# A change to a kernel

A Trainium2 kernel in Tile. Each change is traced through the code before it is run; then its result is given, and at the end why.

## The inputs

From the reference program:

~~~python
D_MODEL = 1024
BATCH = 1
SEQ = 512
DEPTH = 2
N_META = 16
MIX_WIDTH = D_MODEL
FOX_WIDTH = MIX_WIDTH // 2
RET_WIDTH = MIX_WIDTH - FOX_WIDTH
FOX_HEAD_DIM = 64
FOX_HEADS = FOX_WIDTH // FOX_HEAD_DIM
RET_HEADS = 4
RET_HEAD_DIM = RET_WIDTH // RET_HEADS
D_FF = -(-8 * D_MODEL // (3 * 256)) * 256
BLOCK_Q = 128
RET_CHUNK = 128
ROPE_BASE = 10000.0
EPS = 1e-6
FGATE_BIAS_MEAN = 3.0
RET_LOG_GAMMA = tuple(math.log(1.0 - 2.0 ** (-5 - h)) for h in range(RET_HEADS))
IN_SIZES = (FOX_WIDTH, FOX_WIDTH, FOX_WIDTH, FOX_HEADS, RET_WIDTH, RET_WIDTH, RET_WIDTH, RET_WIDTH)
IN_COLS = sum(IN_SIZES)
SPLIT_POINTS = tuple(int(v) for v in np.cumsum(IN_SIZES)[:-1])
kernel_name = "hymba_fox_retnet_hybrid"
_drawn_inputs = setup_inputs
def setup_inputs(seed: int = 0) -> dict:
    key = jax.random.key(seed)
    ks = jax.random.split(key, 12)
    f32 = jnp.float32
    x = jax.random.normal(ks[0], (BATCH, SEQ, D_MODEL), f32)
    meta_tokens = jax.random.normal(ks[1], (N_META, D_MODEL), f32)
    attn_norm = 1.0 + 0.02 * jax.random.normal(ks[2], (DEPTH, D_MODEL), f32)
    w_in = jax.random.normal(ks[3], (DEPTH, D_MODEL, IN_COLS), f32) * D_MODEL ** -0.5
    b_fgate = FGATE_BIAS_MEAN + 0.5 * jax.random.normal(ks[4], (DEPTH, FOX_HEADS), f32)
    ret_gn = 1.0 + 0.02 * jax.random.normal(ks[5], (DEPTH, RET_WIDTH), f32)
    w_out = jax.random.normal(ks[6], (DEPTH, MIX_WIDTH, D_MODEL), f32) * MIX_WIDTH ** -0.5
    ffn_norm = 1.0 + 0.02 * jax.random.normal(ks[7], (DEPTH, D_MODEL), f32)
    w_gate = jax.random.normal(ks[8], (DEPTH, D_MODEL, D_FF), f32) * D_MODEL ** -0.5
    w_up = jax.random.normal(ks[9], (DEPTH, D_MODEL, D_FF), f32) * D_MODEL ** -0.5
    w_down = jax.random.normal(ks[10], (DEPTH, D_FF, D_MODEL), f32) * D_FF ** -0.5
    final_norm = 1.0 + 0.02 * jax.random.normal(ks[11], (D_MODEL,), f32)
    return {"x": x, "meta_tokens": meta_tokens, "attn_norm": attn_norm, "w_in": w_in,
            "b_fgate": b_fgate, "ret_gn": ret_gn, "w_out": w_out, "ffn_norm": ffn_norm,
            "w_gate": w_gate, "w_up": w_up, "w_down": w_down, "final_norm": final_norm}
def setup_inputs(seed=0):
    import zlib
    import numpy as np
    out = dict(_drawn_inputs(seed))
    spreads = {}
    factors = {'ret_gn': 4.224, 'ffn_norm': 2.727, 'final_norm': 2.824}
    for name, (base, spread) in spreads.items():
        noise = np.random.default_rng([zlib.crc32(name.encode()), seed]).standard_normal(out[name].shape)
        drawn = base * np.exp(spread * noise) if base else spread * noise
        out[name] = __import__('jax').numpy.asarray(drawn.astype(out[name].dtype))
    for name, factor in factors.items():
        out[name] = (out[name] * factor).astype(out[name].dtype)
    return out
~~~

## The kernel

This version passes the check below.

~~~python
import math
from contextlib import ExitStack
import numpy as np
import concourse.bass as bass
import concourse.tile as tile
from concourse import mybir
from concourse._compat import with_exitstack
F32 = mybir.dt.float32
F32R = mybir.dt.float32r
AF = mybir.ActivationFunctionType
ALU = mybir.AluOpType
D = 1024
NK = D // 128
SEQ = 512
META = 16
T = SEQ + META
DEPTH = 2
FH = 8
FP = FH // 2
RH = 4
DFF = 2816
NF = DFF // 128
ROUNDS = ((0, 8), (8, 16), (16, 22))
EPS = 1e-6
NBLK = SEQ // 128
PAD = 128 - META
TP = PAD + T
GAMMA = tuple(1.0 - 2.0 ** (-5 - h) for h in range(RH))
NEG = -1.0e30
HALF = T // 2
@with_exitstack
def hybrid_kernel(ctx, tc, x_t, w_in, w_fl, w_out, w_gate, w_up, w_down, vecs, b_fg, rope, decay, mask, ident, out_t):
    nc = tc.nc
    const = ctx.enter_context(tc.tile_pool(name="const", bufs=1))
    state = ctx.enter_context(tc.tile_pool(name="state", bufs=1))
    wp = ctx.enter_context(tc.tile_pool(name="wp", bufs=2))
    att = ctx.enter_context(tc.tile_pool(name="att", bufs=1))
    tmp = ctx.enter_context(tc.tile_pool(name="tmp", bufs=2))
    psd = ctx.enter_context(tc.tile_pool(name="psd", bufs=2, space=bass.MemoryType.PSUM))
    psa = ctx.enter_context(tc.tile_pool(name="psa", bufs=4, space=bass.MemoryType.PSUM))
    h = [state.tile([128, T], F32, name=f"h{k}") for k in range(NK)]
    idt = const.tile([128, 128], F32, name="idt")
    nc.gpsimd.dma_start(idt, ident)
    msk = const.tile([128, 128], F32, name="msk")
    nc.gpsimd.dma_start(msk, mask)
    vec = const.tile([128, vecs.shape[1]], F32, name="vec")
    nc.sync.dma_start(vec, vecs)
    bfg = const.tile([FH, DEPTH], F32, name="bfg")
    nc.gpsimd.dma_start(bfg, b_fg)
    ones = const.tile([128, 128], F32R, name="ones")
    nc.vector.memset(ones.bitcast(F32), 1.0)
    epsc = const.tile([128, 1], F32, name="epsc")
    nc.vector.memset(epsc, EPS)
    onec = const.tile([128, 1], F32, name="onec")
    nc.vector.memset(onec, 1.0)
    p_tiles = [state.tile([128, TP], F32, name=f"p{i}") for i in range(4)]
    pm_tiles = [state.tile([META, 128], F32, name=f"pm{i}") for i in range(2)]
    vt_tiles = [state.tile([128, TP], F32, name=f"vt{i}") for i in range(1)]
    for t in vt_tiles + pm_tiles + p_tiles:
        nc.vector.memset(t, 0.0)
    rot = {"p": 0, "pm": 0, "vt": 0}
    def take(lst, key):
        t = lst[rot[key] % len(lst)]
        rot[key] += 1
        return t
    def sv(t, real, p0=0, p1=128):
        if real:
            return t[p0:p1, META:T]
        return t[p0:p1, 0:T].rearrange("p (a b) -> p a b", a=2)
    def pv(ps, real, p0=0, p1=128):
        if real:
            return ps[p0:p1, 0, 0:SEQ]
        return ps[p0:p1, :, 0:HALF]
    def pieces(real):
        if real:
            return [(META, T)]
        return [(0, HALF), (HALF, T)]
    def vcol(c):
        return vec[:, c:c + 1]
    def split(hi, lo, src):
        nc.scalar.copy(hi, src)
        nc.vector.tensor_sub(lo, src, hi.bitcast(F32))
    jobs = []
    def fetch(j):
        job = jobs[j]
        if "raw" not in job:
            n = job["src"].shape[1]
            job["raw"] = wp.tile([128, NK, 128], F32, name="raw", tag="raw", bufs=3)
            for c0 in range(0, n, 4 if j == 0 else n):
                c1 = min(n, c0 + (4 if j == 0 else n))
                nc.sync.dma_start(job["raw"][:, c0:c1], job["src"][:, c0:c1])
    def convert(j):
        if j >= len(jobs) or "w" in jobs[j]:
            return
        job = jobs[j]
        fetch(j)
        n = job["src"].shape[1]
        hi = wp.tile([128, NK, 128], F32R, name="whi", tag="whi")
        lo = wp.tile([128, NK, 128], F32R, name="wlo", tag="wlo")
        sub = nc.gpsimd.tensor_sub if job["pool"] else nc.vector.tensor_sub
        for c0 in range(0, n, 4):
            c1 = min(n, c0 + 4)
            nc.scalar.copy(hi[:, c0:c1], job["raw"][:, c0:c1])
            sub(lo[:, c0:c1], job["raw"][:, c0:c1], hi[:, c0:c1].bitcast(F32))
        job["w"] = (hi, lo)
    def dense_steps(src, parts, pool=False, banks=False):
        j = len(jobs)
        jobs.append({"src": src, "pool": pool})
        def chunk(k0, k, n, xs, cols, ps, done):
            def go():
                convert(j)
                if k + k0 == 0:
                    convert(j + 1)
                if k == 0:
                    t = [psum_a() for _ in cols] if banks else psum()
                    ps.append(t)
                    ps.append(t if banks else [t[:, b] for b in range(2)])
                hi, lo = jobs[j]["w"]
                xh, xl = xs(k)
                for i, (w, x) in enumerate(((hi, xh), (hi, xl), (lo, xh))):
                    for b, (c0, c1) in enumerate(cols):
                        nc.tensor.matmul(ps[1][b][:, 0:c1 - c0], w[:, k0 + k, :], x[:, c0:c1],
                                         start=(k == 0 and i == 0), stop=(k == n - 1 and i == 2))
                if k == n - 1:
                    done(ps[0])
            return go
        steps = []
        for k0, xs, n, cols, done in parts:
            ps = []
            steps += [chunk(k0, k, n, xs, cols, ps, done) for k in range(n)]
        return steps
    def run(steps):
        for f in steps:
            f()
    def spread(steps, a, b):
        d = (b - a) / max(len(steps) - 1, 1)
        return [(a + i * d, f) for i, f in enumerate(steps)]
    def merge(base, *placed):
        todo = sorted((p for group in placed for p in group), key=lambda p: p[0])
        out = []
        for i, f in enumerate(base):
            while todo and todo[0][0] <= i:
                out.append(todo.pop(0)[1])
            out.append(f)
        return out + [f for _, f in todo]
    def psum():
        return psd.tile([128, 2, 512], F32, name="psd", tag="psd")
    def psum_a():
        return psa.tile([128, 512], F32, name="psa", tag="psa")
    tags = {"tq": ("w", 5), "xsw": ("w", 5), "sq": ("w", 5), "sd": ("w", 5), "ol": ("w", 5), "z": ("w", 5),
            "z2": ("w", 5), "sqh": ("w", 5), "sql": ("w", 5), "r": ("w", 5),
            "mixt": ("mixt", 1), "vr": ("vr", 1), "d": ("d", 2), "sg": ("sg", 1), "R": ("R", 1), "nwt": ("nwt", 1), "ss": ("nwt", 1)}
    def tt(name, dt=F32):
        tag, bufs = tags[name]
        return tmp.tile([128, T], dt, name=name, tag=tag, bufs=bufs)
    def at(tag, dt=F32R, shape=(128, T), bufs=None):
        return att.tile(list(shape), dt, name=tag, tag=tag, bufs=bufs)
    def col_parts(src, cols):
        c_all = slice(cols[0][0], cols[-1][1])
        sh = tt("sqh", F32R)
        sl = tt("sql", F32R)
        split(sh[:, c_all], sl[:, c_all], src[:, c_all])
        return sh, sl
    def col_rstd(parts, n, cols, rname):
        c_all = slice(cols[0][0], cols[-1][1])
        views = [psum_a()[:, 0:c1 - c0] for c0, c1 in cols]
        for i, s in enumerate(parts):
            for v, (c0, c1) in zip(views, cols):
                nc.tensor.matmul(v, ones, s[:, c0:c1], start=(i == 0), stop=(i == 1))
        r = tt(rname)
        a = tt("nwt")
        for v, (c0, c1) in zip(views, cols):
            nc.scalar.activation(r[:, c0:c1], v, AF.Ln, bias=epsc, scale=1.0 / n)
        nc.scalar.activation(r[:, c_all], r[:, c_all], AF.Exp, scale=-0.5)
        nc.vector.tensor_mul(a[:, c_all], r[:, c_all], r[:, c_all])
        for v, (c0, c1) in zip(views, cols):
            nc.vector.scalar_tensor_tensor(a[:, c0:c1], v, n * EPS, a[:, c0:c1], ALU.add, ALU.mult)
        nc.vector.scalar_tensor_tensor(r[:, c_all], a[:, c_all], 3.0 * n, r[:, c_all], ALU.subtract, ALU.mult)
        return r
    RSC = -1.0 / (2.0 * D)
    FULL = ((0, HALF), (HALF, T))
    REAL = ((META, T),)
    def scale_split(st, gcol, cols):
        c = slice(cols[0][0], cols[-1][1])
        st["x"] = []
        for k in range(NK):
            xh = state.tile([128, T], F32R, name=f"xh{k}", tag=f"xh{k}")
            xl = state.tile([128, T], F32R, name=f"xl{k}", tag=f"xl{k}")
            g = vcol(gcol + k)
            nc.scalar.activation(xh[:, c], h[k][:, c], AF.Copy, scale=g)
            nc.vector.scalar_tensor_tensor(xl[:, c], h[k][:, c], g, xh[:, c].bitcast(F32),
                                           ALU.mult, ALU.subtract)
            st["x"].append((xh, xl))
    def squares(st, cols):
        c = slice(cols[0][0], cols[-1][1])
        acc = tt("ss")
        for k in range(NK):
            if k == 0:
                nc.scalar.activation(acc[:, c], h[0][:, c], AF.Square)
            else:
                sq = tt("sq")
                nc.scalar.activation(sq[:, c], h[k][:, c], AF.Square)
                nc.vector.tensor_add(acc[:, c], acc[:, c], sq[:, c])
        st["parts"] = col_parts(acc, cols)
    def rstd(st, cols, rname="R"):
        st["R"] = col_rstd(st["parts"], D, cols, rname)
    FTAGS = [(f"mxh{i}", f"mxl{i}") for i in range(4)] + [("qs0", "qs1"), ("kh0", "kh1"), ("kl0", "kl1"),
                                                          ("rqh", "rql")]
    def f_tile(i):
        return at(FTAGS[i][0]), at(FTAGS[i][1])
    V_ATTN, V_FFN, V_FIN, V_GN = 0, 2 * NK, 4 * NK, 5 * NK
    ROWS = ((0, 64), (64, 128))
    def forget_gates(l, st):
        wfr = wp.tile([128, NK, FH], F32, name="wfr", tag="wfr", bufs=1)
        nc.sync.dma_start(wfr, w_fl[l])
        wf = at("pth", shape=(128, NK, 128))
        nc.gpsimd.memset(wf.bitcast(F32), 0.0)
        split(wf[:, :, 0:FH], wf[:, :, 32:32 + FH], wfr)
        psf = [psum_a() for _ in FULL]
        for i in range(2 * NK):
            k, part = i // 2, i % 2
            for ps, (c0, c1) in zip(psf, FULL):
                nc.tensor.matmul(ps[:, 0:c1 - c0], wf[:, k, :], st["x"][k][part][:, c0:c1],
                                 start=(i == 0), stop=(i == 2 * NK - 1))
        z = tt("z")[0:FH]
        z2 = tt("z2")[0:FH]
        for ps, (c0, c1) in zip(psf, FULL):
            nc.scalar.copy(z2[:, c0:c1], ps[32:32 + FH, 0:c1 - c0])
            nc.vector.tensor_add(z[:, c0:c1], ps[0:FH, 0:c1 - c0], z2[:, c0:c1])
        st["z"] = z
    def forget_sums(l, st):
        z = st["z"]
        z2 = tt("z2")[0:FH]
        nbfg = tmp.tile([FH, 1], F32, name="nbfg", tag="nbfg")
        nc.vector.tensor_scalar_mul(nbfg, bfg[:, l:l + 1], -1.0)
        nc.vector.scalar_tensor_tensor(z, z, RSC, st["R"][0:FH, :], ALU.mult, ALU.mult)
        nc.scalar.activation(z2, z, AF.Abs, bias=bfg[:, l:l + 1])
        nc.scalar.activation(z2, z2, AF.Exp, scale=-1.0)
        nc.scalar.activation(z2, z2, AF.Ln, bias=onec[0:FH])
        nc.scalar.activation(z, z, AF.Relu, scale=-1.0, bias=nbfg)
        nc.vector.tensor_add(z, z, z2)
        nc.vector.tensor_tensor_scan(z2, z, z, 0.0, ALU.add, ALU.max)
        st["cdr"] = tc.dram_tile([FH, T], F32, name=f"cdr{l}")
        nc.sync.dma_start(st["cdr"], z2)
    def silu(t, last=False):
        nc.scalar.activation(t, t, AF.Silu)
        if last:
            tc.keep_in_program_order(nc.scalar.preload_act_table_set("natural_log_exp_and_others"))
    def transpose_into(src, offs, parts=128, width=128):
        out = []
        for j0 in range(0, len(offs), 4):
            grp = offs[j0:j0 + 4]
            ps = psum_a()
            for j, o in enumerate(grp):
                nc.tensor.transpose(ps[:, 128 * j:128 * j + parts], src[:, o:o + width], idt[0:parts, 0:parts])
            out.append((j0, len(grp), ps[:, 0:128 * len(grp)].rearrange("p (j q) -> p j q", j=len(grp))))
        return out
    def fox_dense(l, g, ly, real, st):
        QC = REAL if real else FULL
        def q_done(ps):
            tq = tt("tq")
            nc.vector.scalar_tensor_tensor(sv(tq, real), pv(ps, real), RSC / 8.0, sv(ly["R"], real), ALU.mult, ALU.mult)
            st["q"] = []
            for s in range(2):
                t = at(f"qs{s}")
                a0, a1 = ROWS[s]
                b0, b1 = ROWS[1 - s]
                nc.scalar.copy(sv(t, real, a0, a1), sv(tq, real, a0, a1))
                nc.vector.tensor_sub(sv(t, real, b0, b1), sv(tq, real, a0, a1), sv(t, real, a0, a1).bitcast(F32))
                st["q"].append(t)
        def k_done(ps):
            tk = tt("tq")
            nc.vector.scalar_tensor_tensor(sv(tk, False), pv(ps, False), RSC, sv(ly["R"], False), ALU.mult, ALU.mult)
            st["k"] = []
            for s in range(2):
                kh = at(f"kh{s}")
                kl = at(f"kl{s}")
                a0, a1 = ROWS[s]
                for b0, b1 in (ROWS[s], ROWS[1 - s]):
                    nc.scalar.copy(kh[b0:b1, :], tk[a0:a1, :])
                    nc.vector.tensor_sub(kl[b0:b1, :], tk[a0:a1, :], kh[a0:a1, :].bitcast(F32))
                st["k"].append((kh, kl))
        def v_done(ps):
            vt = take(vt_tiles, "vt")
            for t, (c0, c1) in zip(ps, FULL):
                nc.vector.scalar_tensor_tensor(vt[:, PAD + c0:PAD + c1], t[:, 0:c1 - c0], RSC, ly["R"][:, c0:c1],
                                               ALU.mult, ALU.mult)
            st["vt"] = vt
        return [dense_steps(w_in[l, 3 * g + i], [(0, lambda k: ly["x"][k], NK, c, f)], l + g > 0 or i == 2, i == 2)
                for i, (c, f) in enumerate(((QC, q_done), (FULL, k_done), (FULL, v_done)))]
    def fox_steps(g, st, ly, real):
        blocks = list(range(0 if real else -1, NBLK))
        todo = [(s, b) for s in range(2) for b in blocks]
        info = {}
        def values():
            st["v"] = [at(f"vv{s}", shape=(128, 5, 128)) for s in range(2)]
            for j0, n, p3 in transpose_into(st["vt"], [128 * j for j in range(5)]):
                for s in range(2):
                    v = st["v"][s][:, j0:j0 + n]
                    a0, a1 = ROWS[s]
                    b0, b1 = ROWS[1 - s]
                    nc.scalar.copy(v[:, :, a0:a1], p3[:, :, a0:a1])
                    nc.vector.tensor_sub(v[:, :, b0:b1], p3[:, :, a0:a1], v[:, :, a0:a1].bitcast(F32))
            st["mt"] = tt("mixt")
        def span(b):
            nq = META if b < 0 else 128
            nk = META if b < 0 else META + 128 * (b + 1)
            return nq, nk, (0 if b < 0 else META + 128 * b)
        def scores(s, b):
            nq, nk, q0 = span(b)
            if b == blocks[0]:
                bc = at("bc", F32, bufs=2)
                hd = 2 * g + s
                nc.sync.dma_start(bc, ly["cdr"][hd:hd + 1, :].partition_broadcast(128))
                st["bc"] = bc
            bc = st["bc"]
            segs = FULL if nk == T else ((0, nk),)
            pt = take(pm_tiles, "pm") if b < 0 else take(p_tiles, "p")
            mins = []
            for c0, c1 in segs:
                sc = psum_a()
                for i, kk in enumerate(st["k"][s]):
                    nc.tensor.matmul(sc[:, 0:c1 - c0], st["q"][s][:, q0:q0 + 128], kk[:, c0:c1],
                                     start=(i == 0), stop=(i == 1))
                if c1 == nk:
                    diag = sc[0:nq, c1 - c0 - nq:c1 - c0]
                    nc.vector.tensor_add(diag, diag, msk[0:nq, 0:nq])
                nm = tmp.tile([128, 1], F32, name="nmax", tag="nmax", bufs=6)
                nc.vector.tensor_tensor_reduce(pt[:, PAD + c0:PAD + c1], sc[0:nq, 0:c1 - c0], bc[0:nq, c0:c1],
                                               -1.0, 3.0e38, ALU.add, ALU.min, nm[0:nq])
                mins.append(nm)
            nmax = mins[0]
            if len(mins) > 1:
                nc.vector.tensor_tensor(nmax, mins[0], mins[1], ALU.min)
            rsum = tmp.tile([128, 1], F32, name="rsum", tag="rsum", bufs=4)
            pr = pt[:, PAD:PAD + nk]
            nc.scalar.activation(pr, pr, AF.Exp, bias=nmax[0:nq], scale=-1.0, accum_out=rsum[0:nq])
            nc.vector.reciprocal(rsum[0:nq], rsum[0:nq])
            nc.vector.tensor_scalar_mul(pr, pr, rsum[0:nq])
            info[s, b] = pt
        def turn(s, b):
            nq, nk, q0 = span(b)
            if b == blocks[0]:
                st["pt"] = (at("pth", shape=(128, 5, T)), at("ptl", shape=(128, 5, T)))
            pth, ptl = st["pt"]
            for j0, n, p3 in transpose_into(info[s, b], [128 * j for j in range(b + 2)], nq):
                split(pth[:, j0:j0 + n, q0:q0 + nq], ptl[:, j0:j0 + n, q0:q0 + nq], p3[:, :, 0:nq])
        def product(s):
            mt, v, pt = st["mt"], st["v"][s], st["pt"]
            a0, a1 = ROWS[s]
            b0, b1 = ROWS[1 - s]
            ol = tt("ol")
            if not real:
                po = psum_a()
                for i, pp in enumerate(pt):
                    nc.tensor.matmul(po[:, 0:META], v[:, 0, :], pp[:, 0, 0:META], start=(i == 0), stop=(i == 1))
                nc.scalar.copy(ol[a0:a1, 0:META], po[b0:b1, 0:META])
                nc.vector.tensor_add(mt[a0:a1, 0:META], po[a0:a1, 0:META], ol[a0:a1, 0:META])
            po = psum_a()
            for j in range(5):
                c0 = max(0, 128 * (j - 1))
                for i, pp in enumerate(pt):
                    nc.tensor.matmul(po[:, c0:SEQ], v[:, j, :], pp[:, j, META + c0:T],
                                     start=(j == 0 and i == 0), stop=(j == 4 and i == 1))
            nc.scalar.copy(ol[a0:a1, META:T], po[b0:b1, :])
            nc.vector.tensor_add(mt[a0:a1, META:T], po[a0:a1, :], ol[a0:a1, META:T])
            if s == 1:
                mh, ml = f_tile(2 * (g % 2))
                split(sv(mh, real), sv(ml, real), sv(mt, real))
                st["mix"] = (mh, ml)
        steps = []
        n = len(todo)
        lag = 3
        for i in range(n + lag):
            if i < n:
                steps.append(lambda a=todo[i]: scores(*a))
            if i == 1:
                steps.append(values)
            if i >= lag:
                s, b = todo[i - lag]
                if s == 1 and b == blocks[0]:
                    steps.append(lambda: product(0))
                steps.append(lambda a=(s, b): turn(*a))
        steps.append(lambda: product(1))
        cut = len(steps) - lag - 1
        return steps[:cut], steps[cut:]
    KOFF = (0, 128, 256, 384, T - 128)
    def ret_dense(l, hd, ly, real, st, which):
        QC = REAL if real else FULL
        def rope_done(nm, rl):
            def go(ps):
                xsw = tt("xsw")
                nc.scalar.copy(sv(xsw, rl, 0, 64), pv(ps, rl, 64, 128))
                nc.scalar.copy(sv(xsw, rl, 64, 128), pv(ps, rl, 0, 64))
                nc.vector.tensor_mul(sv(xsw, rl), sv(xsw, rl), sv(ly["sr"], rl))
                t1 = tt("tq")
                nc.vector.tensor_mul(sv(t1, rl), pv(ps, rl), sv(ly["cr"], rl))
                nc.vector.tensor_add(sv(t1, rl), sv(t1, rl), sv(xsw, rl))
                th = at(nm + "h")
                tl = at(nm + "l")
                split(sv(th, rl), sv(tl, rl), sv(t1, rl))
                st[nm] = (th, tl)
            return go
        def v_done(ps):
            vr = tt("vr")
            nc.vector.scalar_tensor_tensor(sv(vr, False), pv(ps, False), RSC, sv(ly["R"], False), ALU.mult, ALU.mult)
            st["vr"] = vr
        def g_done(ps):
            sg = tt("sg")
            nc.vector.scalar_tensor_tensor(sv(sg, real), pv(ps, real), RSC, sv(ly["R"], real), ALU.mult, ALU.mult)
            silu(sv(sg, real), True)
            st["sg"] = sg
        base = 3 * FP + 4 * hd
        job = {"q": (0, QC, rope_done("rq", real)), "k": (1, FULL, rope_done("rk", False)),
               "v": (2, FULL, v_done), "g": (3, QC, g_done)}
        return sum([dense_steps(w_in[l, base + job[c][0]], [(0, lambda k: ly["x"][k], NK, job[c][1], job[c][2])], True)
                    for c in which], [])
    def ret_steps(l, hd, st, real):
        QC = REAL if real else FULL
        qlo = META if real else 0
        kept = {}
        def values():
            vh = at("rvh", shape=(128, 5, 128))
            vl = at("rvl", shape=(128, 5, 128))
            vc = at("vc", F32, shape=(128, 5, 128))
            mean = tmp.tile([128, 5, 1], F32, name="mean", tag="mean")
            for j0, n, p3 in transpose_into(st["vr"], KOFF):
                mn = mean[:, j0:j0 + n]
                nc.vector.tensor_reduce(mn, p3, axis=mybir.AxisListType.X, op=ALU.add)
                nc.vector.tensor_scalar_mul(mn, mn, 1.0 / 128.0)
                nc.vector.tensor_sub(vc[:, j0:j0 + n], p3, mn.to_broadcast([128, n, 128]))
            split(vh, vl, vc)
            st["rv"] = (vh, vl)
        def q_start(j):
            return max(qlo, KOFF[j] if j < 4 else SEQ)
        def scores(grp):
            if grp[0] == 0:
                dec = at("dec", F32, (128, T + META), 1)
                nc.gpsimd.dma_start(dec, decay[hd])
                st["dec"] = dec
            dec = st["dec"]
            (qh, ql), (kh, kl) = st["rq"], st["rk"]
            sd = tt("sd")
            used = 0
            ps = None
            reads = []
            for j in grp:
                q0 = q_start(j)
                d0 = T if j == 4 else q0 - KOFF[j]
                n = T - q0
                for c0, c1 in (((0, HALF), (HALF, n)) if n > 512 else ((0, n),)):
                    if ps is None or n > 512:
                        ps = psum_a()
                    off = used if len(grp) > 1 else 0
                    sc = ps[:, off:off + c1 - c0]
                    ko = KOFF[j]
                    for i, (a, b) in enumerate(((kh, qh), (kh, ql), (kl, qh))):
                        nc.tensor.matmul(sc, a[:, ko:ko + 128], b[:, q0 + c0:q0 + c1], start=(i == 0), stop=(i == 2))
                    reads.append((slice(used + c0, used + c1), sc, slice(d0 + c0, d0 + c1)))
                kept[j] = (used, grp[0])
                used += n
            for o, sc, dd in reads:
                nc.vector.tensor_mul(sd[:, o], sc, dec[:, dd])
            sh = at("rsh", bufs=2)
            sl = at("rsl", bufs=2)
            split(sh[:, 0:used], sl[:, 0:used], sd[:, 0:used])
            kept["t", grp[0]] = (sh, sl)
        def product(grp):
            vh, vl = st["rv"]
            if grp[0] == 0:
                st["po"] = psum_a()
                st["d"] = tt("d")
            po, d = st["po"], st["d"]
            for j in grp:
                used, g0 = kept[j]
                sh, sl = kept["t", g0]
                q0 = q_start(j)
                qa = max(q0, META)
                for i, (a, b) in enumerate(((vh, sh), (vh, sl), (vl, sh))):
                    nc.tensor.matmul(po[:, qa - META:SEQ], a[:, j, :], b[:, used + qa - q0:used + T - q0],
                                     start=(j == 0 and i == 0), stop=(j == 4 and i == 2))
                if j == 0 and not real:
                    pm = psum_a()
                    for i, (a, b) in enumerate(((vh, sh), (vh, sl), (vl, sh))):
                        nc.tensor.matmul(pm[:, 0:META], a[:, 0, :], b[:, 0:META], start=(i == 0), stop=(i == 2))
                    nc.scalar.copy(d[:, 0:META], pm[:, 0:META])
                if j == 4:
                    nc.scalar.copy(d[:, META:T], po)
                    sq = tt("sq")
                    nc.scalar.activation(sv(sq, real), sv(d, real), AF.Square)
                    st["parts"] = col_parts(sq, QC)
        def head_norm():
            d = st["d"]
            r = col_rstd(st["parts"], 128, QC, "r")
            gn = tmp.tile([128, 1], F32, name="gn", tag="gn")
            nc.vector.tensor_scalar_mul(gn, vcol(V_GN + l * RH + hd), -1.0 / 256.0)
            nc.vector.scalar_tensor_tensor(sv(d, real), sv(d, real), gn, sv(r, real), ALU.mult, ALU.mult)
        def gate():
            d, sg = st["d"], st["sg"]
            nc.vector.tensor_mul(sv(d, real), sv(d, real), sv(sg, real))
            mh, ml = f_tile(2 * (hd % 2) + 1)
            split(sv(mh, real), sv(ml, real), sv(d, real))
            st["mix"] = (mh, ml)
        G = ((0,), (1,), (2, 3, 4))
        return [values] + [lambda g=g: scores(g) for g in G] + [lambda g=g: product(g) for g in G] + [head_norm, gate]
    def add_h(m, real):
        def go(ps):
            nc.vector.tensor_add(sv(h[m], real), pv(ps, real), sv(h[m], real))
        return go
    def out_proj(l, rnd, mix, real):
        cols = REAL if real else FULL
        xs = lambda k: mix[k]["mix"]
        return sum([dense_steps(w_out[l, rnd, m2], [(4 * s, xs, 4, cols, add_h(2 * m2 + s, real)) for s in range(2)],
                                True) for m2 in range(NK // 2)], [])
    def ffn(l, st, real, last):
        QC = REAL if real else FULL
        xs = lambda k: st["x"][k]
        sgs, acts = {}, {}
        def g_done(f):
            def go(ps):
                sg = tt("sg")
                nc.vector.scalar_tensor_tensor(sv(sg, real), pv(ps, real), RSC, sv(st["R"], real), ALU.mult, ALU.mult)
                silu(sv(sg, real), f == NF - 1)
                sgs[f] = sg
            return go
        def u_done(f, f0):
            def go(ps):
                u = tt("tq")
                nc.vector.scalar_tensor_tensor(sv(u, real), pv(ps, real), RSC, sv(st["R"], real), ALU.mult, ALU.mult)
                nc.vector.tensor_mul(sv(u, real), sv(u, real), sv(sgs[f], real))
                fh, fl = f_tile(f - f0)
                split(sv(fh, real), sv(fl, real), sv(u, real))
                acts[f] = (fh, fl)
            return go
        def add_part(m, c0, c1):
            def go(ps):
                nc.vector.tensor_add(h[m][:, c0:c1], ps[:, 0, 0:c1 - c0], h[m][:, c0:c1])
            return go
        steps = []
        for f0, f1 in ROUNDS:
            for f in range(f0, f1):
                steps += dense_steps(w_gate[l, f], [(0, xs, NK, QC, g_done(f))])
                steps += dense_steps(w_up[l, f], [(0, xs, NK, QC, u_done(f, f0))])
            act = lambda k, f0=f0: acts[f0 + k]
            down = [w_down[l, m, :, f0:f1] for m in range(NK)]
            if last and f1 == NF:
                halves = ((META, META + SEQ // 2), (META + SEQ // 2, T))
                n = f1 - f0
                rnd = []
                for c0, c1 in halves:
                    for m in range(NK):
                        rnd += dense_steps(down[m], [(0, act, n, ((c0, c1),), add_part(m, c0, c1))], m % 2 == 0)
                first = rnd[:2 * n]
                rnd[:2 * n] = first[:n - 1] + first[n:2 * n - 1] + [first[n - 1], first[2 * n - 1]]
                fin = [{}, {}]
                places = []
                for i, late in ((0, 8), (1, 0)):
                    def sums(i=i):
                        squares(fin[i], halves[i:i + 1])
                    def out(i=i):
                        scaled(fin[i], *halves[i])
                        final(fin[i], *halves[i])
                    end = (i + 1) * NK * n
                    places += [(end, sums), (end + late, out)]
                steps += merge(rnd, places)
            else:
                for m in range(NK):
                    steps += dense_steps(down[m], [(0, act, f1 - f0, QC, add_h(m, real))])
        return steps
    gf = const.tile([128, NK], F32, name="gf")
    nc.vector.tensor_scalar_mul(gf, vec[:, V_FIN:V_FIN + NK], RSC)
    def final(st, c0, c1):
        rstd(st, ((c0, c1),), "r")
        for k in range(NK):
            y = st["y"][k][:, c0:c1]
            mul = nc.gpsimd.tensor_mul if k % 3 == 2 else nc.vector.tensor_mul
            mul(y, y, st["R"][:, c0:c1])
            eng = nc.sync if k % 2 else nc.scalar
            eng.dma_start(out_t[k, :, c0 - META:c1 - META], y)
    def scaled(st, c0, c1):
        st["y"] = []
        for k in range(NK):
            y = state.tile([128, T], F32, name=f"y{k}", tag=f"xh{k}")
            nc.scalar.activation(y[:, c0:c1], h[k][:, c0:c1], AF.Copy, scale=gf[:, k:k + 1])
            st["y"].append(y)
    def layer(l):
        real = l == DEPTH - 1
        QC = REAL if real else FULL
        ly, ff = {}, {}
        fox = [{} for _ in range(FP)]
        ret = [{} for _ in range(RH)]
        def ropes():
            for i, n in enumerate(("cr", "sr")):
                t = at(n, F32)
                nc.gpsimd.dma_start(t, rope[i])
                nc.vector.scalar_tensor_tensor(t, t, RSC, ly["R"], ALU.mult, ALU.mult)
                ly[n] = t
        def fd(g):
            return fox_dense(l, g, ly, real, fox[g])
        def rd(hd, which):
            return ret_dense(l, hd, ly, real, ret[hd], which)
        mixes = [[fox[0], ret[0], fox[1], ret[1]], [fox[2], ret[2], fox[3], ret[3]]]
        fs = [fox_steps(g, fox[g], ly, real) for g in range(FP)]
        rs = [ret_steps(l, hd, ret[hd], real) for hd in range(RH)]
        plan = []
        def start():
            if l == 0:
                fetch(0)
                for k in range(NK):
                    nc.sync.dma_start(h[k], x_t[k])
                    if k == 0:
                        fetch(1)
            scale_split(ly, V_ATTN + l * NK, FULL)
            squares(ly, FULL)
        def start_ffn():
            scale_split(ff, V_FFN + l * NK, QC)
            squares(ff, QC)
        q, k, v = fd(0)
        qk = [f for pair in zip(q, k) for f in pair]
        stats = [lambda: rstd(ly, FULL)]
        gates = [lambda: forget_gates(l, ly)]
        sums = [lambda: forget_sums(l, ly)]
        plan = [start]
        if l == 0:
            plan += qk[:-2] + gates + stats + sums + qk[-2:]
        else:
            plan += qk[:6] + stats + gates + sums + qk[6:]
        plan += v + [ropes]
        def ret_places(hd, at_values, at_scores, at_norm, at_gate):
            f = rs[hd]
            return ([(at_values, f[0])] + spread(f[1:4], at_scores, at_scores + 4) +
                    spread(f[4:7], max(at_scores, at_values - 4) + 5, max(at_scores, at_values - 4) + 9) + [(at_norm, f[7]), (at_gate, f[8])])
        for g in range(2):
            main, rest = fs[g]
            plan += merge(rd(g, "vqkg") + sum(fd(g + 1), []),
                          spread(main, 8 if g == 0 else 1, 31), spread(rest, 33, 39),
                          ret_places(g, 13, 33.5, 47.5, 48))
        main, rest = fs[2]
        op = out_proj(l, 0, mixes[0], real)
        op[:8] = op[0:3] + op[4:7] + [op[3], op[7]]
        plan += merge(op + sum(fd(3), []), spread(main, 1, 31), spread(rest, 33, 39))
        main, rest = fs[3]
        base = rd(2, "qkv") + rd(3, "qkv") + rd(2, "g") + rd(3, "g")
        op = out_proj(l, 1, mixes[1], real)
        base += op[0:3] + op[4:7]
        plan += merge(base, spread(main, 1, 46), spread(rest, 48, 56),
                      ret_places(2, 27, 22, 37, 57), ret_places(3, 51.5, 45.5, 61, 64.5))
        plan += [op[3], op[7]] + op[8:]
        up = ffn(l, ff, real, real)
        plan += [start_ffn] + up[:7] + [lambda: rstd(ff, QC)] + up[7:]
        return plan
    plan = [f for l in range(DEPTH) for f in layer(l)]
    nc.scalar.preload_act_table_set("natural_log_exp_and_others")
    with tc.manual_schedule(engines={mybir.EngineType.PE}):
        run(plan)
def _tables():
    inv = (np.float32(10000.0) ** (-np.arange(0, 128, 2, dtype=np.float32) / np.float32(128))).astype(np.float32)
    ang = np.arange(T, dtype=np.float32)[None, :] * inv[:, None]
    cos, sin = np.cos(ang), np.sin(ang)
    rope = np.stack([np.concatenate([cos, cos], 0), np.concatenate([-sin, sin], 0)]).astype(np.float32)
    decay = np.zeros((RH, 128, T + META), np.float64)
    k = np.arange(128)[:, None]
    q = np.arange(T)[None, :]
    for hd in range(RH):
        lg = math.log(GAMMA[hd])
        decay[hd, :, :T] = np.where(q >= k, np.exp(np.maximum(q - k, 0) * lg), 0.0)
        kk = T - 128 + k
        qq = SEQ + np.arange(META)[None, :]
        decay[hd, :, T:] = np.where((qq >= kk) & (kk >= SEQ), np.exp(np.maximum(qq - kk, 0) * lg), 0.0)
    decay = (decay * 128.0 ** -0.5).astype(np.float32)
    mask = np.where(np.arange(128)[None, :] <= np.arange(128)[:, None], 0.0, NEG).astype(np.float32)
    return rope, decay, mask, np.eye(128, dtype=np.float32)
def kernel(x, meta_tokens, attn_norm, w_in, b_fgate, ret_gn, w_out, ffn_norm, w_gate, w_up, w_down, final_norm):
    import concourse.bacc as bacc
    from concourse.bass_utils import run_bass_kernel_spmd
    a = {n: np.asarray(v) for n, v in locals().items()
         if n in ("x", "meta_tokens", "attn_norm", "w_in", "b_fgate", "ret_gn", "w_out", "ffn_norm",
                  "w_gate", "w_up", "w_down", "final_norm")}
    x_t = np.concatenate([a["meta_tokens"], a["x"][0]], 0).T.reshape(NK, 128, T)
    wi = a["w_in"]
    cols = []
    for p in range(FP):
        for o in (0, 512, 1024):
            cols.append(np.arange(o + 128 * p, o + 128 * p + 128))
    for hd in range(RH):
        for o in (1544, 2056, 2568, 3080):
            cols.append(np.arange(o + 128 * hd, o + 128 * hd + 128))
    cols = np.concatenate(cols)
    def tiles(w):
        n = w.shape[2] // 128
        return w.reshape(DEPTH, w.shape[1] // 128, 128, n, 128).transpose(0, 3, 2, 1, 4)
    def col(v):
        return v.reshape(-1, 128).T
    rope, decay, mask, ident = _tables()
    order = [0, 4, 1, 5, 2, 6, 3, 7]
    wo = a["w_out"].reshape(DEPTH, 8, 128, D)[:, order].reshape(DEPTH, 2, 4, 128, 4, 2, 128).transpose(0, 1, 4, 3, 5, 2, 6).reshape(DEPTH, 2, 4, 128, 8, 128)
    ins = {
        "x_t": x_t,
        "w_in": tiles(wi[:, :, cols]),
        "w_fl": wi[:, :, 1536:1544].reshape(DEPTH, NK, 128, FH).transpose(0, 2, 1, 3),
        "w_out": wo,
        "w_gate": tiles(a["w_gate"]),
        "w_up": tiles(a["w_up"]),
        "w_down": tiles(a["w_down"]),
        "vecs": np.concatenate([col(a["attn_norm"]), col(a["ffn_norm"]), col(a["final_norm"]), col(a["ret_gn"])], 1),
        "b_fg": a["b_fgate"].T,
        "rope": rope,
        "decay": decay,
        "mask": mask,
        "ident": ident,
    }
    nc = bacc.Bacc("TRN2", target_bir_lowering=False, num_devices=1)
    arrays, args = {}, []
    for n, v in ins.items():
        v = np.ascontiguousarray(v)
        arrays[n] = v
        args.append(nc.dram_tensor(n, v.shape, mybir.dt.from_np(v.dtype), kind="ExternalInput").ap())
    args.append(nc.dram_tensor("out_t", (NK, 128, SEQ), F32, kind="ExternalOutput").ap())
    with tile.TileContext(nc) as tc:
        hybrid_kernel(tc, *args)
    r = run_bass_kernel_spmd(nc, [arrays], core_ids=[0])
    o = r.results[0]["out_t"]
    return np.ascontiguousarray(o.reshape(D, SEQ).T).reshape(1, SEQ, D)
~~~

## The check

Each version is built for the chip and then run in the instruction-level simulator with its race detector on. The run must end, and the outputs must be finite and agree with the reference within bounds. A version can fail by a data race, a semaphore race, a deadlock, NaN or inf, wrong values, a read of memory that it has not written, or a refusal by the build. The simulator fills memory that was never written with NaN and refuses most reads of bytes that still belong to an earlier tile. Tile gives a tile its slot at its first write; tiles of one tag take their slots in the order in which the code first writes them, while other ready work may be reordered; a deadlock over slots is found when the kernel is built. The race detector takes semaphore waits and drains, with what follows from them, as order. Queue order serves between TensorE's matmuls and transposes, except in the row-tile case below; on another engine it does not order a compute instruction's write after an earlier compute instruction's read, whatever the distance. It also counts as data races, when nothing orders them, two engines on one PSUM bank and 32-partition quadrant, reads included; two matmuls from different row tiles of one tiling mode into one bank and quadrant; and two Pool instructions in which different Q7 cores both read or both write the same 16 partitions, the cores being counted from each operand's start partition. A wait on an engine's compute instruction covers its earlier compute instructions. Most reads of SBUF or PSUM bytes last written under another tensor's name are refused, padding included.

## Change 1, to the kernel above

~~~diff
--- before.py
+++ after.py
@@ -89,28 +89,30 @@
             for c0 in range(0, n, 4 if j == 0 else n):
                 c1 = min(n, c0 + (4 if j == 0 else n))
                 nc.sync.dma_start(job["raw"][:, c0:c1], job["src"][:, c0:c1])
-    def convert(j):
-        if j >= len(jobs) or "w" in jobs[j]:
+    def convert(j, upto=NK):
+        if j >= len(jobs):
             return
         job = jobs[j]
         fetch(j)
         n = job["src"].shape[1]
-        hi = wp.tile([128, NK, 128], F32R, name="whi", tag="whi")
-        lo = wp.tile([128, NK, 128], F32R, name="wlo", tag="wlo")
+        if "w" not in job:
+            job["w"] = (wp.tile([128, NK, 128], F32R, name="whi", tag="whi"),
+                        wp.tile([128, NK, 128], F32R, name="wlo", tag="wlo"))
+            job["split"] = 0
+        hi, lo = job["w"]
         sub = nc.gpsimd.tensor_sub if job["pool"] else nc.vector.tensor_sub
-        for c0 in range(0, n, 4):
+        while job["split"] < min(n, upto):
+            c0 = job["split"]
             c1 = min(n, c0 + 4)
             nc.scalar.copy(hi[:, c0:c1], job["raw"][:, c0:c1])
             sub(lo[:, c0:c1], job["raw"][:, c0:c1], hi[:, c0:c1].bitcast(F32))
-        job["w"] = (hi, lo)
-    def dense_steps(src, parts, pool=False, banks=False):
+            job["split"] = c1
+    def dense_steps(src, parts, pool=False, banks=False, ahead=(1, 4)):
         j = len(jobs)
         jobs.append({"src": src, "pool": pool})
         def chunk(k0, k, n, xs, cols, ps, done):
             def go():
                 convert(j)
-                if k + k0 == 0:
-                    convert(j + 1)
                 if k == 0:
                     t = [psum_a() for _ in cols] if banks else psum()
                     ps.append(t)
@@ -123,6 +125,9 @@
                                          start=(k == 0 and i == 0), stop=(k == n - 1 and i == 2))
                 if k == n - 1:
                     done(ps[0])
+                for half, at_step in enumerate(ahead):
+                    if k0 + k == at_step:
+                        convert(j + 1, 4 * half + 4)
             return go
         steps = []
         for k0, xs, n, cols, done in parts:
@@ -147,8 +152,8 @@
         return psd.tile([128, 2, 512], F32, name="psd", tag="psd")
     def psum_a():
         return psa.tile([128, 512], F32, name="psa", tag="psa")
-    tags = {"tq": ("w", 5), "xsw": ("w", 5), "sq": ("w", 5), "sd": ("w", 5), "ol": ("w", 5), "z": ("w", 5),
-            "z2": ("w", 5), "sqh": ("w", 5), "sql": ("w", 5), "r": ("w", 5),
+    tags = {"tq": ("w", 4), "xsw": ("w", 4), "sq": ("w", 4), "sd": ("w", 4), "ol": ("w", 4), "z": ("w", 4),
+            "z2": ("w", 4), "sqh": ("sqh", 1), "sql": ("sql", 1), "r": ("w", 4),
             "mixt": ("mixt", 1), "vr": ("vr", 1), "d": ("d", 2), "sg": ("sg", 1), "R": ("R", 1), "nwt": ("nwt", 1), "ss": ("nwt", 1)}
     def tt(name, dt=F32):
         tag, bufs = tags[name]
@@ -286,7 +291,9 @@
                 nc.vector.scalar_tensor_tensor(vt[:, PAD + c0:PAD + c1], t[:, 0:c1 - c0], RSC, ly["R"][:, c0:c1],
                                                ALU.mult, ALU.mult)
             st["vt"] = vt
-        return [dense_steps(w_in[l, 3 * g + i], [(0, lambda k: ly["x"][k], NK, c, f)], l + g > 0 or i == 2, i == 2)
+        first = l + g == 0
+        return [dense_steps(w_in[l, 3 * g + i], [(0, lambda k: ly["x"][k], NK, c, f)], not first or i == 2, i == 2,
+                            ((), (7, 7))[i] if first and i < 2 else (1, 4))
                 for i, (c, f) in enumerate(((QC, q_done), (FULL, k_done), (FULL, v_done)))]
     def fox_steps(g, st, ly, real):
         blocks = list(range(0 if real else -1, NBLK))
@@ -317,6 +324,7 @@
             segs = FULL if nk == T else ((0, nk),)
             pt = take(pm_tiles, "pm") if b < 0 else take(p_tiles, "p")
             mins = []
+            normalise()
             for c0, c1 in segs:
                 sc = psum_a()
                 for i, kk in enumerate(st["k"][s]):
@@ -335,14 +343,20 @@
             rsum = tmp.tile([128, 1], F32, name="rsum", tag="rsum", bufs=4)
             pr = pt[:, PAD:PAD + nk]
             nc.scalar.activation(pr, pr, AF.Exp, bias=nmax[0:nq], scale=-1.0, accum_out=rsum[0:nq])
-            nc.vector.reciprocal(rsum[0:nq], rsum[0:nq])
-            nc.vector.tensor_scalar_mul(pr, pr, rsum[0:nq])
             info[s, b] = pt
+            info["open"] = (pr, rsum[0:nq])
+        def normalise():
+            if "open" in info:
+                pr, rs = info.pop("open")
+                nc.vector.reciprocal(rs, rs)
+                nc.vector.tensor_scalar_mul(pr, pr, rs)
         def turn(s, b):
             nq, nk, q0 = span(b)
             if b == blocks[0]:
                 st["pt"] = (at("pth", shape=(128, 5, T)), at("ptl", shape=(128, 5, T)))
             pth, ptl = st["pt"]
+            if (s, b) == todo[-2]:
+                normalise()
             for j0, n, p3 in transpose_into(info[s, b], [128 * j for j in range(b + 2)], nq):
                 split(pth[:, j0:j0 + n, q0:q0 + nq], ptl[:, j0:j0 + n, q0:q0 + nq], p3[:, :, 0:nq])
         def product(s):
@@ -422,14 +436,16 @@
         def values():
             vh = at("rvh", shape=(128, 5, 128))
             vl = at("rvl", shape=(128, 5, 128))
-            vc = at("vc", F32, shape=(128, 5, 128))
             mean = tmp.tile([128, 5, 1], F32, name="mean", tag="mean")
             for j0, n, p3 in transpose_into(st["vr"], KOFF):
                 mn = mean[:, j0:j0 + n]
                 nc.vector.tensor_reduce(mn, p3, axis=mybir.AxisListType.X, op=ALU.add)
-                nc.vector.tensor_scalar_mul(mn, mn, 1.0 / 128.0)
-                nc.vector.tensor_sub(vc[:, j0:j0 + n], p3, mn.to_broadcast([128, n, 128]))
-            split(vh, vl, vc)
+                nc.vector.tensor_scalar_mul(mn, mn, -1.0 / 128.0)
+                for j in range(n):
+                    nc.scalar.activation(vh[:, j0 + j], p3[:, j], AF.Identity, bias=mn[:, j])
+                for j in range(n):
+                    nc.vector.scalar_tensor_tensor(vl[:, j0 + j], p3[:, j], mn[:, j], vh[:, j0 + j].bitcast(F32),
+                                                   ALU.add, ALU.subtract)
             st["rv"] = (vh, vl)
         def q_start(j):
             return max(qlo, KOFF[j] if j < 4 else SEQ)
@@ -624,17 +640,16 @@
         if l == 0:
             plan += qk[:-2] + gates + stats + sums + qk[-2:]
         else:
-            plan += qk[:6] + stats + gates + sums + qk[6:]
+            plan += q[:7] + stats + q[7:] + gates + sums + k
         plan += v + [ropes]
-        def ret_places(hd, at_values, at_scores, at_norm, at_gate):
+        def ret_places(hd, *places):
             f = rs[hd]
-            return ([(at_values, f[0])] + spread(f[1:4], at_scores, at_scores + 4) +
-                    spread(f[4:7], max(at_scores, at_values - 4) + 5, max(at_scores, at_values - 4) + 9) + [(at_norm, f[7]), (at_gate, f[8])])
+            return list(zip(places, (f[0], f[1], f[2], f[4], f[3], f[5], f[6], f[7], f[8])))
         for g in range(2):
             main, rest = fs[g]
             plan += merge(rd(g, "vqkg") + sum(fd(g + 1), []),
                           spread(main, 8 if g == 0 else 1, 31), spread(rest, 33, 39),
-                          ret_places(g, 13, 33.5, 47.5, 48))
+                          ret_places(g, 13, 33.5, 35.5, 37.5, 39, 40.5, 43, 47.5, 48))
         main, rest = fs[2]
         op = out_proj(l, 0, mixes[0], real)
         op[:8] = op[0:3] + op[4:7] + [op[3], op[7]]
@@ -644,14 +659,15 @@
         op = out_proj(l, 1, mixes[1], real)
         base += op[0:3] + op[4:7]
         plan += merge(base, spread(main, 1, 46), spread(rest, 48, 56),
-                      ret_places(2, 27, 22, 37, 57), ret_places(3, 51.5, 45.5, 61, 64.5))
+                      ret_places(2, 26.5, 22, 24, 30.5, 32, 34, 36.5, 41, 57),
+                      ret_places(3, 51, 45.5, 47.5, 55, 56, 58, 60.5, 65, 65))
         plan += [op[3], op[7]] + op[8:]
         up = ffn(l, ff, real, real)
         plan += [start_ffn] + up[:7] + [lambda: rstd(ff, QC)] + up[7:]
         return plan
     plan = [f for l in range(DEPTH) for f in layer(l)]
     nc.scalar.preload_act_table_set("natural_log_exp_and_others")
-    with tc.manual_schedule(engines={mybir.EngineType.PE}):
+    with tc.manual_schedule(engines={mybir.EngineType.PE, mybir.EngineType.DVE, mybir.EngineType.Activation}):
         run(plan)
 def _tables():
     inv = (np.float32(10000.0) ** (-np.arange(0, 128, 2, dtype=np.float32) / np.float32(128))).astype(np.float32)
~~~

### Trace

1. The hunks in order.
- `convert(j, upto=NK)`: fills `whi`/`wlo` (2 slots each) in portions, counted by `job["split"]`.
- `dense_steps`: `convert(j + 1)` moves after the matmuls, to steps in `ahead`, by default 1 and 4.
- `tags`: `w` goes from 5 to 4 slots; `sqh` and `sql` get one slot each.
- `fox_dense`: `ahead` is `()` for the first q and `(7, 7)` for the first k.
- Fox `scores`/`turn`: reciprocal and scaling move to `normalise()`, through `info["open"]`.
- `values` of ret: `vc` goes; ACT writes `vh`, DVE writes `vl`, the mean is negated.
- Layer plan: layer 1 runs q, stats, gates, sums, k; ret places are listed one by one, product 0 before scores 2.
- `manual_schedule` now also fixes the DVE and Activation order.

2. Portions. With n=8, step 1 calls `convert(j+1, 4)`: `split` goes 0 to 4. Step 4 calls with 8: 4 to 8. Step 0 of the next job calls `convert(j)` with nothing left. With n=6, step 4 gives `c0=4, c1=6`. `out_proj` counts `k0 + k` over 0..7, reordered as 0,1,2,4,5,6,3,7; steps 1 and 4 both occur. If a portion were missing, `convert(j)` at the head of `go` would finish it before the matmul. No unwritten weight is read.

3. First pair in layer 0: order q0,k0,...,q7,k7. Job 0 is converted at q0, job 1 at k0, filling both slots. Job 2 is converted at k7, after q7 and k7 have issued the last reads of jobs 0 and 1. Closed. In layer 1, q precedes k whole, with the default places; `rstd` precedes q[7], whose `q_done` reads `ly["R"]`, and gates precede sums.

4. With fixed ACT order, can a first write wait for a reader that comes later in the code? The last down round has n=6, ordered A0..A4, B0..B4, A5, B5. B1 calls `convert(C, 4)`, the third `whi`, while A5 still reads A's slot. ACT stalls on C's copy until A5. PE runs B2, B3, B4, A5: B's second portion was converted at A4, A5's weights at or before A0, and `acts[21]` comes from the earlier `u_done`. None of these needs an ACT or DVE instruction behind the stall, so A5 runs and the slot frees.

5. The `w` tag with 4 slots. Held across steps: only `z`, from gates to sums; gates need `z` and `z2`, sums another `z2`, with `stats` between using tags `R`, `nwt` and no `w` slot. Rope holds `xsw` and `tq`; ret scores hold `sd`; products hold `ol` or `sq`; `r` lives within one call. At most three are live. `sqh`/`sql` at one slot: parts are made in `start`, `start_ffn`, ret product 2 or `sums` of the final halves. Ret 2 makes them at 36.5 and uses them at 41, ret 3 at 60.5 and 65; g at 43 and 47.5. `rstd(ly)` and `rstd(ff)` use theirs before another is made. Closed.

6. Space: `w` from 5 to 4 slots plus two new ones is +2112 bytes per partition; `vc` gone is -2560. Net -448.

7. Ret places. The zip gives values, s0, s1, p0, s2, p1, p2, norm, gate. `rsh`/`rsl` have 2 slots, and s2 writes the third pair: p0 must read the first earlier. 37.5 < 39, 30.5 < 32, 55 < 56 hold. `values` precedes p0 everywhere (13, 26.5, 51), and v is done at base 7, 23 and 47.

8. Ret 2's s2 at 32 against ret 3's q: base is 8 steps each of q, k, v for head 2, then q of head 3 at 24..31. `rope_done` at base[31] writes a new `rqh`/`rql` (1 slot), and only afterwards, before base[32], do the s2 matmuls read head 2's `rqh`. Does that lock? ACT stalls on the copy into `th`, DVE on `tl`. PE goes on from base[31] to s2: nine matmuls into one `psum_a` tile (272+144+16 = 432 columns). They need head 2's `rk`/`rq`, already written, and a PSUM slot. `po` of p0 holds one of four; the other holders' readers all stand earlier in the code than base[31]'s split. Fox steps: layer 0 has 19 in main at 2.5 apart, one at 31 and the next at 33.5; layer 1 has 29.9 and 33.1. So none falls between. PE finishes s2, the slot frees, ACT and DVE go on. Head 3's k, at base[39], is after s2. This stays a forward wait on PE only, provided the manual order is kept per engine, as the `engines=` argument reads.

9. PSUM slots: `po` is held 37.5..43 or 30.5..36.5 or 55..60.5. Transposes of five offsets take two; `scores` pieces take at most two. `banks=True` holds two for v at base 48..55, but the fox rest ends at 39 and norm is at 47.5. At most three are live together. Closed.

10. Fox `normalise`. Scores i leaves `open`; scores i+1 closes it at its head, and its turn comes in iteration i+3. The last, `todo[-1]`, is closed in `turn(todo[-2])`, ahead of its own turn. `p_tiles` (4) is reused by scores i+4 at the earliest, after turn i. `rsum` has 4 slots and one or two live. The first scaling of each group pops the key, so none is scaled twice.

11. Ret `values`: mean is -sum/128; `vh` = p3 + mn by `AF.Identity`, `bias=mn[:, j]` of shape [128, 1]; `vl` = (p3 + mn) - `vh`. DVE has one PSUM tensor input, legal. ACT and DVE both read one bank, but these are tracked tiles, so they are serialised. The Trainium skill lists identity among the cheap functions in every table set, so the `natural_log_exp_and_others` set need not be switched. Nothing read `vc` elsewhere.

12. `sg`, one slot: ret 2's is written at base 55 and read at gate 57; ret 3's is written at 63 and read at 65, norm before gate by stable sort. `op` step k=2 needs the fox 3 mix made at 56, and k=3 stands after the merge. Closed.

13. Weighing: the riskiest access is the write of head 3's `rqh` ahead of head 2's s2 in step 8, with A5 in step 4 its like; both close because PE's path to the late reader needs nothing behind the stalled write. Arithmetic and space hold. The forecast is a pass, with a build-time deadlock as the main remaining doubt.

Verdict before the run: it passes the check (chance of passing: 77 in 100).

### Result

The version passed the check.

## Why change 1 passed

A near version deadlocked:

~~~text
DeadlockException: Deadlock detected!
Tile cr_8433 (needed by I-8434, InstDMACopy from kernel.py::611) is waiting for a slot of tag 'cr' (without tag= or offset=, a tile's tag is its name) of pool 'att' (bufs=1); all of that tag's slots are held by cr_464.
Tile sr_8436 (needed by I-8437, InstDMACopy from kernel.py::611) is waiting for a slot of tag 'sr' (without tag= or offset=, a tile's tag is its name) of pool 'att' (bufs=1); all of that tag's slots are held by sr_467.
[cut]
~~~

From that version to this one:

~~~diff
--- before.py
+++ after.py
@@ -643,13 +643,12 @@
             plan += q[:7] + stats + q[7:] + gates + sums + k
         plan += v + [ropes]
-        def ret_places(hd, at_values, at_scores, at_norm, at_gate):
+        def ret_places(hd, *places):
             f = rs[hd]
-            return ([(at_values, f[0])] + spread(f[1:4], at_scores, at_scores + 4) +
-                    spread(f[4:7], max(at_scores, at_values - 4) + 5, max(at_scores, at_values - 4) + 9) + [(at_norm, f[7]), (at_gate, f[8])])
+            return list(zip(places, (f[0], f[1], f[2], f[4], f[3], f[5], f[6], f[7], f[8])))
         for g in range(2):
             main, rest = fs[g]
             plan += merge(rd(g, "vqkg") + sum(fd(g + 1), []),
                           spread(main, 8 if g == 0 else 1, 31), spread(rest, 33, 39),
-                          ret_places(g, 13, 33.5, 47.5, 48))
+                          ret_places(g, 13, 33.5, 35.5, 37.5, 39, 40.5, 43, 47.5, 48))
         main, rest = fs[2]
         op = out_proj(l, 0, mixes[0], real)
@@ -661,5 +660,6 @@
         base += op[0:3] + op[4:7]
         plan += merge(base, spread(main, 1, 46), spread(rest, 48, 56),
-                      ret_places(2, 27, 22, 37, 57), ret_places(3, 51.5, 45.5, 61, 64.5))
+                      ret_places(2, 26.5, 22, 24, 30.5, 32, 34, 36.5, 41, 57),
+                      ret_places(3, 51, 45.5, 47.5, 55, 56, 58, 60.5, 65, 65))
         plan += [op[3], op[7]] + op[8:]
         up = ffn(l, ff, real, real)
~~~

The tightest place is the pair `rsh`/`rsl` with `bufs=2`. A head's scores make three pairs, so the third split in `scores((2, 3, 4))` must wait until `product((0,))` has read the first. The rule comes from the code and the stated slot behaviour: with Activation and DVE now in manual order, nothing written later on those engines can pass that stalled split.

`product` also needs `rvh`/`rvl`, which `values` fills on those two engines. The new tuple `(f[0], f[1], f[2], f[4], f[3], ...)` puts values before product 0 and product 0 before scores 2: 26.5, 30.5, 32 for head 2 and 51, 55, 56 for head 3.

In the near version, `ret_places(2, 27, 22, 37, 57)` gave scores 22, 24, 26, values 27, product 28. The split at 26 waits for the product, and the product waits for `values` queued behind the split. Head 3 had the same order: 49.5, 51.5, 52.5.

The printed part of the message names only `cr`/`sr`. Layer 1's copies wait for layer 0's `cr_464`/`sr_467`, whose last readers are head 3's key rope at `base[39]`. A stop at 26 precedes that read, while one at 49.5 follows it, so head 2 is the likely site. The earlier passing kernel had these old places too, but only PE was in manual order there.

On a chip. No chip run of this version is shown, and a pass in the simulator leaves that open.

The trace in hindsight. The forecast was right. Step 7 decided it: it names the third `rsh`/`rsl` pair, requires product 0 before scores 2, and checks that `values` precedes product 0 for every head. It does not spell out the cycle that the opposite order makes, and step 13 ranks the `rqh` write above it. Recounted: nine matmuls over 272+144+16 = 432 columns, 19 main fox steps 2.5 apart, net space -448 bytes. Step 8 rested on a reading of the `engines=` argument. The pass settles the doubt about a build-time deadlock, including the waits in steps 4 and 8.

To carry over. When a change fixes the program order of more engines, check for each tag with fewer slots than tiles that the read freeing a slot needs nothing queued behind the write that waits for it on those engines. Here that meant placing `values` and the first product ahead of the third scores.
